# A change to a kernel

A Trainium2 kernel in Tile. Each change is traced through the code before it is run; then its result is given, and at the end why.

## The inputs

From the reference program:

~~~python
D_MODEL = 2048
BATCH = 1
SEQ = 512
DEPTH = 2
D_MIX = D_MODEL
SSD_WIDTH = D_MIX // 2
SSD_HEAD_DIM = 64
SSD_HEADS = SSD_WIDTH // SSD_HEAD_DIM
SSD_GROUPS = 2
SSD_STATE = 128
SSD_CONV = 4
SSD_CHUNK = 128
SSD_CONV_DIM = SSD_WIDTH + 2 * SSD_GROUPS * SSD_STATE
CFM_WIDTH = D_MIX // 4
CFM_KERNEL = 31
ATT_WIDTH = D_MIX // 4
ATT_HEAD_DIM = 64
ATT_V_DIM = 2 * ATT_HEAD_DIM
ATT_HEADS = ATT_WIDTH // ATT_V_DIM
Q_BLOCK = 128
ROPE_THETA = 10000.0
EPS = 1e-6
SPLIT_SIZES = (
    SSD_WIDTH,
    SSD_CONV_DIM,
    SSD_HEADS,
    CFM_WIDTH,
    CFM_WIDTH,
    CFM_WIDTH,
    ATT_HEADS * 2 * ATT_HEAD_DIM,
    ATT_HEADS * 2 * ATT_HEAD_DIM,
    ATT_HEADS * ATT_V_DIM,
    ATT_WIDTH,
)
D_IN = 6160
kernel_name = "hybrid_ssd_conformer_diffattn_parallel_heads"
_drawn_inputs = setup_inputs
def setup_inputs(seed: int = 0) -> dict:
    key = jax.random.key(seed)
    ks = jax.random.split(key, 24)
    f32 = jnp.float32
    nrm = lambda k, shape, s: jax.random.normal(k, shape, f32) * s
    u = jax.random.uniform(ks[6], (DEPTH, SSD_HEADS), f32)
    dt0 = jnp.exp(u * (math.log(0.1) - math.log(0.001)) + math.log(0.001))
    return {
        "x": nrm(ks[0], (BATCH, SEQ, D_MODEL), 1.0),
        "norm_w": 1.0 + nrm(ks[1], (DEPTH, D_MODEL), 0.02),
        "w_in": nrm(ks[2], (DEPTH, D_MODEL, D_IN), D_MODEL ** -0.5),
        "ssd_conv_w": nrm(ks[3], (DEPTH, SSD_CONV, SSD_CONV_DIM), SSD_CONV ** -0.5),
        "ssd_conv_b": nrm(ks[4], (DEPTH, SSD_CONV_DIM), 0.02),
        "ssd_dt_bias": dt0 + jnp.log(-jnp.expm1(-dt0)),
        "ssd_a_log": jnp.log(jax.random.uniform(ks[7], (DEPTH, SSD_HEADS), f32, 1.0, 16.0)),
        "ssd_d": 1.0 + nrm(ks[8], (DEPTH, SSD_HEADS), 0.1),
        "ssd_norm_w": 1.0 + nrm(ks[9], (DEPTH, SSD_WIDTH), 0.02),
        "cfm_conv_w": nrm(ks[10], (DEPTH, CFM_KERNEL, CFM_WIDTH), CFM_KERNEL ** -0.5),
        "cfm_conv_b": nrm(ks[11], (DEPTH, CFM_WIDTH), 0.02),
        "cfm_ln_w": 1.0 + nrm(ks[12], (DEPTH, CFM_WIDTH), 0.02),
        "cfm_ln_b": nrm(ks[13], (DEPTH, CFM_WIDTH), 0.02),
        "att_q_norm_w": 1.0 + nrm(ks[14], (DEPTH, ATT_HEAD_DIM), 0.02),
        "att_k_norm_w": 1.0 + nrm(ks[15], (DEPTH, ATT_HEAD_DIM), 0.02),
        "att_lambda_q1": nrm(ks[16], (DEPTH, ATT_HEAD_DIM), 0.1),
        "att_lambda_k1": nrm(ks[17], (DEPTH, ATT_HEAD_DIM), 0.1),
        "att_lambda_q2": nrm(ks[18], (DEPTH, ATT_HEAD_DIM), 0.1),
        "att_lambda_k2": nrm(ks[19], (DEPTH, ATT_HEAD_DIM), 0.1),
        "att_subln_w": 1.0 + nrm(ks[20], (DEPTH, ATT_V_DIM), 0.02),
        "w_out": nrm(ks[21], (DEPTH, D_MIX, D_MODEL), 0.5 * D_MIX ** -0.5),
    }
def setup_inputs(seed=0):
    import zlib
    import numpy as np
    out = dict(_drawn_inputs(seed))
    spreads = {}
    factors = {'norm_w': 3.501,
     'ssd_conv_b': 4.059,
     'ssd_norm_w': 5.877,
     'cfm_conv_b': 8.0,
     'cfm_ln_w': 8.0,
     'cfm_ln_b': 8.0,
     'att_q_norm_w': 8.0,
     'att_k_norm_w': 8.0,
     'att_lambda_q1': 2.979,
     'att_lambda_k1': 4.784,
     'att_lambda_q2': 6.321,
     'att_lambda_k2': 8.0,
     'att_subln_w': 8.0,
     'ssd_d': 42.695}
    for name, (base, spread) in spreads.items():
        noise = np.random.default_rng([zlib.crc32(name.encode()), seed]).standard_normal(out[name].shape)
        drawn = base * np.exp(spread * noise) if base else spread * noise
        out[name] = __import__('jax').numpy.asarray(drawn.astype(out[name].dtype))
    for name, factor in factors.items():
        out[name] = (out[name] * factor).astype(out[name].dtype)
    return out
~~~

## The kernel

This version passes the check below.

~~~python
import math
from contextlib import ExitStack, nullcontext
import concourse.bass as bass
import concourse.tile as tile
from concourse import mybir
from concourse._compat import with_exitstack
F32 = mybir.dt.float32
F32R = mybir.dt.float32r
AF = mybir.ActivationFunctionType
ALU = mybir.AluOpType
AX = mybir.AxisListType
P = 128
S = 512
D = 2048
KB = D // P
DEPTH = 2
EPS = 1e-6
NH = 16
NEG = -1e30
LEAD = 2000
PL0, PL1, CL, QL, AL0, AL1 = 1, 2, 2, 2, 3, 1
TCUT = (0, 6, 11, 16, 21, 24, 32)
CH_BC, CH_X0, CH_X1, CH_A, CH_G, CH_CZ, CH_Q, CH_K, CH_V, CH_AZ, CH_Z0, CH_Z1 = range(12)
CHUNK_COL = (2048, 1024, 1536, 2576, 3088, 3600, 4112, 4624, 5136, 5648, 0, 512)
PP_CW, PP_CB, PP_SN, PP_FW, PP_FB, PP_LW, PP_LB, PP_SL = 0, 48, 60, 68, 192, 196, 200, 204
PP_N = 205
RP_DTB, RP_AL, RP_QW, RP_KW, RP_LAM = 0, 16, 32, 96, 160
RP_N = 416
C_ID, C_TRI, C_STR, C_AM, C_ONE, C_DTS, C_ROPE = 0, 128, 256, 384, 512, 640, 656
C_N = 656 + 4 * 64
@with_exitstack
def kernel_body(
    ctx: ExitStack, tc: tile.TileContext, xT, nw, w_in, w_dt, w_out, pp, rp, dskip, consts, out
):
    nc = tc.nc
    ctx_pool = lambda name, bufs, **kw: ctx.enter_context(tc.tile_pool(name=name, bufs=bufs, **kw))
    cpool = ctx_pool("const", 1)
    big = ctx_pool("big", 1)
    wraw = ctx_pool("wraw", 2)
    wsp = ctx_pool("wsp", 4)
    work = ctx_pool("work", 4)
    small = ctx_pool("small", 3)
    lay = ctx_pool("lay", 1)
    dram = ctx_pool("dram", 1, space=bass.MemoryType.DRAM)
    ps_p = ctx_pool("ps_p", 4, space=bass.MemoryType.PSUM)
    ps_s = ctx_pool("ps_s", 4, space=bass.MemoryType.PSUM)
    V, A, G, T = nc.vector, nc.scalar, nc.gpsimd, nc.tensor
    urgent = lambda: tc.high_priority(2 * LEAD) if lead[0] else nullcontext()
    soon = lambda: tc.high_priority(LEAD)
    lead = [False]
    def rw():
        return work.tile([P, S + 4], F32, tag="rw", name="rw")[:, 0:S]
    def sa():
        return work.tile([P, S], F32, tag="sa", name="sa", bufs=3)
    def wt2():
        return work.tile([P, S], F32, tag="wT", name="wT", bufs=2)
    def psm():
        return ps_s.tile([P, S], F32, tag="ps_s", name="ps_s")
    def lt(shape, tag, dt=F32):
        return lay.tile(shape, dt, tag=tag, name=tag)
    blk = lambda n: slice(n * P, n * P + P)
    h8 = lambda ap: ap.rearrange("p (h d) -> p h d", h=8)
    v3 = lambda ap: ap.rearrange("p (a b) -> p a b", a=4)
    nwt = cpool.tile([P, DEPTH, KB], F32, name="nwt")
    cst = cpool.tile([P, C_N], F32, name="cst")
    ppt = cpool.tile([P, DEPTH, PP_N], F32, name="ppt")
    dsk = cpool.tile([P, DEPTH, 8], F32, name="dsk")
    epst = cpool.tile([P, 1], F32, name="epst")
    ident = cst[:, C_ID:C_ID + P]
    tri = cst[:, C_TRI:C_TRI + P]
    strict = cst[:, C_STR:C_STR + P]
    amask = cst[:, C_AM:C_AM + P]
    ones = cst[:, C_ONE:C_ONE + P]
    xh = [cpool.tile([P, S], F32R, name=f"xh{k}") for k in range(KB)]
    xl = [cpool.tile([P, S], F32R, name=f"xl{k}") for k in range(KB)]
    def split(hi, lo, src):
        A.copy(hi, src)
        V.tensor_tensor(lo, src, hi.bitcast(F32), ALU.subtract)
    sqx = [None]
    def put_x(k, src):
        split(xh[k], xl[k], src)
        if k == 0:
            sqx[0] = lt([P, S], "rb")
            A.activation(sqx[0], src, AF.Square)
        else:
            t = sa()
            A.activation(t, src, AF.Square)
            V.tensor_tensor(sqx[0], sqx[0], t, ALU.add)
    pace = [None]
    def weights(src, scales):
        with urgent():
            raw = wraw.tile([P, 2, S], F32, tag="wraw", name="wraw")
            nc.sync.dma_start(out=raw, in_=src)
            res = []
            for j in range(2):
                h = wsp.tile([P, S], F32R, tag="wh", name="wh")
                lo = wsp.tile([P, S], F32R, tag="wl", name="wl")
                if scales[j] is None:
                    split(h, lo, raw[:, j, :])
                else:
                    A.activation(h, raw[:, j, :], AF.Copy, scale=scales[j])
                    pace[0] = V.scalar_tensor_tensor(lo, raw[:, j, :], scales[j], h.bitcast(F32), ALU.mult,
                                                     ALU.subtract).ins
                res.append((h, lo))
        return res
    clock, queue = [0], []
    def after(n, fn):
        queue.append((clock[0] + n, fn))
    def paced(fn):
        with tc.issue_after(pace[0]):
            fn()
    def ahead(fn):
        def run():
            with soon():
                fn()
        return run
    def tick():
        clock[0] += 1
        due = [q for q in queue if q[0] <= clock[0]]
        queue[:] = [q for q in queue if q[0] > clock[0]]
        with soon():
            for _, fn in due:
                fn()
    def project(src, order, act, scales, cm, jobs=(), pre=None):
        banks = [ps_p.tile([P, S], F32, tag="ps_p", name="ps_p") for _ in range(4)]
        N = KB // 2
        for n, kk in enumerate(order):
            tick()
            if pre:
                pre(kk)
            wt = weights(src[kk], scales[2 * kk:2 * kk + 2])
            order_jb = [(j, b) for j in range(2) for b in range(4)]
            if n == N - 1:
                order_jb.sort(key=lambda jb: jb[1])
            for j, b in order_jb:
                k = 2 * kk + j
                first, last = n == 0 and j == 0, n == N - 1 and j == 1
                h, lo = wt[j]
                ah, al = act[k]
                c = blk(b)
                if cm:
                    T.matmul(banks[b], h[:, c], ah, start=first, stop=False)
                    T.matmul(banks[b], h[:, c], al, start=False, stop=False)
                    T.matmul(banks[b], lo[:, c], ah, start=False, stop=last)
                else:
                    T.matmul(banks[b], ah[:, c], h, start=first, stop=False)
                    T.matmul(banks[b], ah[:, c], lo, start=False, stop=False)
                    T.matmul(banks[b], al[:, c], h, start=False, stop=last)
            for job in jobs[len(jobs) * n // N:len(jobs) * (n + 1) // N]:
                job()
        return banks
    def rsqrt_bcast(acc, n, tag):
        ps = psm()
        T.matmul(ps, ones, acc, start=True, stop=True)
        r = lt([P, S], tag)
        A.activation(r, ps, AF.Sqrt, scale=1.0 / n, bias=epst)
        V.reciprocal(r, r)
        return r
    nc.sync.dma_start(out=nwt, in_=nw)
    V.memset(epst, EPS)
    def load_params():
        nc.sync.dma_start(out=cst, in_=consts)
        nc.sync.dma_start(out=ppt, in_=pp)
        for l in range(DEPTH):
            for half in range(2):
                nc.sync.dma_start(out=dsk[half * 64:half * 64 + 64, l, :], in_=dskip[l, half].partition_broadcast(64))
    def load_x(kk):
        if kk == 4:
            load_params()
        for k in (2 * kk, 2 * kk + 1):
            t = big.tile([P, S], F32, tag=f"xs{k}" if k < 8 else "vp"[(k - 8) // 4] + f"{k % 4}", name=f"xraw{k}")
            nc.sync.dma_start(out=t, in_=xT[k])
            put_x(k, t)
    late = []
    for l in range(DEPTH):
        lam_init = 0.8 - 0.6 * math.exp(-0.3 * l)
        col = lambda c, l=l: ppt[:, l, c:c + 1]
        rpt = lt([P, RP_N], "rpt")
        row = lambda c, n, rpt=rpt: rpt[:, c:c + n]
        xact = [(xh[k], xl[k]) for k in range(KB)]
        in_scales = [nwt[:, l, k:k + 1] for k in range(KB)]
        def in_proj(ch, cm, jobs=(), pre=None, l=l, xact=xact, in_scales=in_scales):
            return project([w_in[l, ch, kk] for kk in range(KB // 2)], range(KB // 2), xact, in_scales, cm, jobs, pre)
        psd = psm()
        wdp = []
        def dt_prep(l=l, wdp=wdp, rpt=rpt, in_scales=in_scales):
            nc.sync.dma_start(out=rpt, in_=rp[l].partition_broadcast(P))
            wd = lt([P, KB, 16], "wd")
            nc.sync.dma_start(out=wd, in_=w_dt[l])
            for q in range(4):
                t = big.tile([P, 4, P], F32R, tag=f"o{q}", name="wdp")
                V.memset(t[:, :, 32:P].bitcast(F32), 0.0)
                for j in range(4):
                    k = 4 * q + j
                    A.activation(t[:, j, 0:16], wd[:, k, :], AF.Copy, scale=in_scales[k])
                    V.scalar_tensor_tensor(t[:, j, 16:32], wd[:, k, :], in_scales[k], t[:, j, 0:16].bitcast(F32),
                                           ALU.mult, ALU.subtract)
                    wdp.append(t[:, j, :])
        def dt_mm(n, wdp=wdp, psd=psd):
            for k in (2 * n, 2 * n + 1):
                T.matmul(psd, wdp[k], xh[k], start=(k == 0), stop=False)
                T.matmul(psd, wdp[k], xl[k], start=False, stop=(k == KB - 1))
        rstd_t = lt([P, 4], "rstd_t")
        rstd = lt([P, S], "rstd")
        def x_stats(rstd=rstd, rstd_t=rstd_t):
            ps = psm()
            T.matmul(ps, ones, sqx[0], start=True, stop=True)
            A.activation(rstd, ps, AF.Sqrt, scale=1.0 / D, bias=epst)
            V.reciprocal(rstd, rstd)
            ps = psm()
            for t in range(4):
                T.matmul(ps[:, t:t + 1], sqx[0][:, blk(t)], ones[:, 0:1], start=True, stop=True)
            A.activation(rstd_t, ps[:, 0:4], AF.Sqrt, scale=1.0 / D, bias=epst)
            V.reciprocal(rstd_t, rstd_t)
        def first_pre(kk, l=l, x_stats=x_stats):
            if l == 0:
                load_x(kk)
            if kk == (7, 5)[l]:
                x_stats()
        lmul = lt([P, 2], "lmul")
        def lam_job(row=row, lam_init=lam_init):
            lm = small.tile([P, 2, 64], F32, tag="lm", name="lm", bufs=1)
            lam = row(RP_LAM, 256).rearrange("p (a b d) -> p a b d", a=2, b=2)
            V.tensor_tensor(lm, lam[:, :, 0, :], lam[:, :, 1, :], ALU.mult)
            ls = small.tile([P, 2], F32, tag="ls", name="ls", bufs=1)
            V.tensor_reduce(ls, lm, AX.X, ALU.add)
            A.activation(ls, ls, AF.Exp)
            V.memset(lmul[:, 0:1], 1.0)
            V.tensor_tensor(lmul[:, 1:2], ls[:, 1:2], ls[:, 0:1], ALU.subtract)
            V.tensor_scalar(lmul[:, 1:2], lmul[:, 1:2], lam_init, None, ALU.subtract)
        banks = in_proj(CH_BC, True, late + [dt_prep] + [lambda n=n: dt_mm(n) for n in range(8)] + [lam_job], first_pre)
        late = []
        lead[0] = True
        def evac(banks, pad=0, rstd=rstd):
            res = []
            with urgent():
                for b in banks:
                    t = work.tile([P, S + 4], F32, tag="rw", name="rw")
                    if pad:
                        V.memset(t[:, 0:pad], 0.0)
                    V.tensor_tensor(t[:, pad:pad + S], b, rstd, ALU.mult)
                    res.append(t)
            return res
        sm64 = lambda tag: lt([P, 4, 16], tag)
        dt, s1, s2, s3, a_t, acs, dec, cdec = (sm64(n) for n in ("dt", "s1", "s2", "s3", "a_t", "acs", "dec", "cdec"))
        acr = [None]
        dtr = [lt([32, S], "rc")]
        V.tensor_copy(dtr[0], psd[0:32, :])
        def dt_post(dtr=dtr, rstd_t=rstd_t, row=row, dt=dt, s1=s1, s2=s2, s3=s3, a_t=a_t):
            ps = psm()
            for t in range(4):
                T.matmul(ps[:, t * 16:t * 16 + 16], dtr[0][:, blk(t)], cst[0:32, C_DTS:C_DTS + 16], start=True, stop=True)
            V.tensor_tensor(dt, v3(ps[:, 0:64]), rstd_t.unsqueeze(2).broadcast_to([P, 4, 16]), ALU.mult)
            V.tensor_tensor(dt, dt, row(RP_DTB, 16).unsqueeze(1).broadcast_to([P, 4, 16]), ALU.add)
            V.scalar_tensor_tensor(s1, dt, -1.0, dt, ALU.mult, ALU.max)
            A.activation(s1, s1, AF.Exp, scale=-1.0)
            V.tensor_scalar(s2, s1, 2.0, None, ALU.add)
            V.reciprocal(s2, s2)
            V.tensor_tensor(s1, s1, s2, ALU.mult)
            V.tensor_tensor(s2, s1, s1, ALU.mult)
            V.tensor_scalar(s3, s2, 1.0 / 17.0, None, ALU.mult)
            for c in (15.0, 13.0, 11.0, 9.0, 7.0, 5.0, 3.0):
                V.scalar_tensor_tensor(s3, s3, 1.0 / c, s2, ALU.add, ALU.mult)
            V.tensor_scalar(s1, s1, 2.0, None, ALU.mult)
            V.scalar_tensor_tensor(s3, s3, 1.0, s1, ALU.add, ALU.mult)
            V.scalar_tensor_tensor(dt, dt, 0.0, s3, ALU.max, ALU.add)
            ea = lt([P, 16], "ea")
            A.activation(ea, row(RP_AL, 16), AF.Exp)
            V.scalar_tensor_tensor(a_t, dt, -1.0, ea.unsqueeze(1).broadcast_to([P, 4, 16]), ALU.mult, ALU.mult)
            after(3, dt_sums)
        def dt_sums(a_t=a_t, acs=acs, dec=dec, cdec=cdec, acr=acr):
            af = a_t.rearrange("p a b -> p (a b)")
            ps = psm()
            T.matmul(ps[:, 0:64], tri, af, start=True, stop=True)
            T.matmul(ps[:, 64:128], strict, af, start=True, stop=True)
            T.matmul(ps[:, 128:192], ones, af, start=True, stop=True)
            V.tensor_copy(acs, v3(ps[:, 0:64]))
            A.activation(dec, v3(ps[:, 64:128]), AF.Exp)
            A.activation(cdec, v3(ps[:, 128:192]), AF.Exp)
            ps = psm()
            for c in range(4):
                T.matmul(ps[0:16, blk(c)], a_t[:, c, :], tri, start=True, stop=True)
            r = lt([16, S], "rc")
            A.copy(r, ps[0:16, :])
            acr[0] = dram.tile([16, S], F32, name="acr")
            G.dma_start(out=acr[0], in_=r)
        def conv4(raw, ci, dst, col=col):
            w = lambda j: col(PP_CW + 4 * ci + j)
            V.tensor_scalar(dst, raw[:, 3:3 + S], w(3), None, ALU.mult)
            for j in range(3):
                V.scalar_tensor_tensor(dst, raw[:, j:j + S], w(j), dst, ALU.mult, ALU.add)
            A.activation(dst, dst, AF.Silu, bias=col(PP_CB + ci))
        raws = evac(banks, 3)
        bc = [big.tile([P, S], F32, tag=f"v{i}", name=f"bc{i}") for i in range(4)]
        bT, cT = bc[0:2], bc[2:4]
        jobs = [ahead(dt_post)] + [lambda i=i, raws=raws, bc=bc, conv4=conv4: conv4(raws[i], 8 + i, bc[i]) for i in range(4)]
        xs = [None] * 8
        st, cbm, xdt = [None] * 2, [None] * 2, [[None] * 4, [None] * 4]
        def ssd_start(g, bT=bT, cT=cT, st=st, cbm=cbm):
            st[g] = big.tile([P, 4, S], F32, tag=("kT", "qT")[g], name=f"st{g}")
            ps = psm()
            for c in range(3):
                T.transpose(ps[:, blk(c)], bT[g][:, blk(c)], ident)
            A.copy(st[g][:, 3, 0:3 * P], ps[:, 0:3 * P])
            ps = psm()
            for c in range(4):
                T.matmul(ps[:, blk(c)], bT[g][:, blk(c)], cT[g][:, blk(c)], start=True, stop=True)
            cbm[g] = lt([P, S], f"tab{g}")
            V.tensor_tensor(v3(cbm[g]), v3(ps), tri.unsqueeze(1).broadcast_to([P, 4, P]), ALU.mult)
        def ssd_chunk(g, c, xs=xs, st=st, xdt=xdt, dt=dt, dec=dec, cdec=cdec):
            bt8 = lambda t3: t3[:, c, 8 * g:8 * g + 8].unsqueeze(2).broadcast_to([P, 8, 64])
            ps = psm()
            for j in range(4):
                T.transpose(ps[:, blk(j)], xs[4 * g + j][:, blk(c)], ident)
            t = big.tile([P, S], F32, tag=f"p{c}", name=f"xdt{c}")
            V.tensor_tensor(h8(t), h8(ps), bt8(dt), ALU.mult)
            xdt[g][c] = t
            if c == 3:
                return
            dsx = sa()
            V.tensor_tensor(h8(dsx), h8(t), bt8(dec), ALU.mult)
            def state():
                ps = psm()
                T.matmul(ps, st[g][:, 3, blk(c)], dsx, start=True, stop=True)
                if c == 0:
                    A.copy(st[g][:, 0, :], ps)
                else:
                    V.tensor_tensor(h8(st[g][:, c, :]), h8(st[g][:, c - 1, :]), bt8(cdec), ALU.mult)
                    V.tensor_tensor(st[g][:, c, :], st[g][:, c, :], ps, ALU.add)
            after(CL, state)
        def ssd_pair(i, l=l, xs=xs, st=st, xdt=xdt, cbm=cbm, cT=cT, acs=acs, acr=acr):
            g, j = i // 4, i % 4
            ms = [big.tile([P, S], F32, tag=f"o{2 * (i % 2) + half}", name="m") for half in range(2)]
            e = wt2()
            for half in range(2):
                r = acr[0][2 * i + half]
                G.dma_start(out=ms[half], in_=r.partition_broadcast(P))
                G.dma_start(out=e[half * 64:half * 64 + 64, P:S], in_=r[P:S].partition_broadcast(64))
            def decays():
                for half in range(2):
                    m = ms[half]
                    for c in range(4):
                        V.tensor_scalar(m[:, blk(c)], m[:, blk(c)], acs[:, c, 2 * i + half:2 * i + half + 1], 0.0,
                                        ALU.subtract, ALU.min)
                    A.activation(m, m, AF.Exp)
                    V.tensor_tensor(m, m, cbm[g], ALU.mult)
                A.activation(e[:, P:S], e[:, P:S], AF.Exp)
            def sums():
                yd = psm()
                for half in range(2):
                    hh = (2 * i + half) % 8 * 64
                    for c in range(4):
                        T.matmul(yd[half * 64:half * 64 + 64, blk(c)], xdt[g][c][:, hh:hh + 64], ms[half][:, blk(c)],
                                 start=True, stop=True)
                V.scalar_tensor_tensor(xs[i], xs[i], dsk[:, l, i:i + 1], yd, ALU.mult, ALU.add)
                yo = psm()
                for c in range(1, 4):
                    T.matmul(yo[:, blk(c)], st[g][:, c - 1, blk(j)], cT[g][:, blk(c)], start=True, stop=True)
                V.tensor_tensor(e[:, P:S], e[:, P:S], yo[:, P:S], ALU.mult)
                V.tensor_tensor(xs[i][:, P:S], xs[i][:, P:S], e[:, P:S], ALU.add)
            after(PL0, decays)
            after(PL0 + PL1, sums)
        def conv_x(i, raws, xs=xs, conv4=conv4):
            xs[i] = big.tile([P, S], F32, tag=f"xs{i}", name=f"xs{i}")
            conv4(raws[i % 4], i, xs[i])
        def ssd_jobs(g):
            jb = [lambda: ssd_start(g)] + [lambda c=c: ssd_chunk(g, c) for c in range(4)]
            for i in range(4 * g, 4 * g + 4):
                jb += [lambda i=i: ssd_pair(i)]
            return jb
        banks = in_proj(CH_X0, True, jobs)
        raws = evac(banks, 3)
        g0 = [lambda i=i, raws=raws: conv_x(i, raws) for i in range(4)] + ssd_jobs(0)
        banks = in_proj(CH_X1, True, g0[0:8])
        raws = evac(banks, 3)
        g1 = [lambda i=i, raws=raws: conv_x(i, raws) for i in range(4, 8)] + ssd_jobs(1)
        u, ca = [], []
        banks = in_proj(CH_A, True, g0[8:] + g1[0:4])
        with urgent():
            for i in range(4):
                t = big.tile([P, 30 + S], F32, tag=f"u{i}", name=f"u{i}")
                V.memset(t[:, 0:30], 0.0)
                V.tensor_tensor(t[:, 30:30 + S], banks[i], rstd, ALU.mult)
                u.append(t)
        banks = in_proj(CH_G, True, g1[4:])
        raws = evac(banks)
        def cfm_u(raws=raws, u=u):
            for i in range(4):
                t = raws[i][:, 0:S]
                A.activation(t, t, AF.Sigmoid)
                V.tensor_tensor(u[i][:, 30:30 + S], u[i][:, 30:30 + S], t, ALU.mult)
        def cfm_taps(i, lo, hi, u=u, ca=ca, col=col):
            w = lambda j: col(PP_FW + 31 * i + j)
            if lo == 0:
                ca.append(big.tile([P, S], F32, tag=f"ca{i}", name=f"ca{i}"))
                V.tensor_scalar(ca[i], u[i][:, 30:30 + S], w(30), col(PP_FB + i), ALU.mult, ALU.add)
                lo = 1
            for j in range(lo - 1, hi - 1):
                V.scalar_tensor_tensor(ca[i], u[i][:, j:j + S], w(j), ca[i], ALU.mult, ALU.add)
        taps = [lambda i=i, lo=lo: paced(lambda: cfm_taps(i, lo, min(31, lo + 4))) for i in range(4) for lo in range(0, 31, 4)]
        def cfm_norm(ca=ca, col=col):
            mean = sa()
            V.tensor_tensor(mean, ca[0], ca[1], ALU.add)
            V.tensor_tensor(mean, mean, ca[2], ALU.add)
            V.tensor_tensor(mean, mean, ca[3], ALU.add)
            after(1, lambda: cfm_var(mean))
        def cfm_var(mean, ca=ca):
            ps = psm()
            T.matmul(ps, ones, mean, start=True, stop=True)
            mb = sa()
            A.activation(mb, ps, AF.Copy, scale=1.0 / 512)
            sqa = sa()
            for i in range(4):
                V.tensor_tensor(ca[i], ca[i], mb, ALU.subtract)
                if i == 0:
                    A.activation(sqa, ca[i], AF.Square)
                else:
                    t = sa()
                    A.activation(t, ca[i], AF.Square)
                    V.tensor_tensor(sqa, sqa, t, ALU.add)
            after(2, lambda: cfm_scale(sqa))
        def cfm_scale(sqa, ca=ca, col=col):
            rl = rsqrt_bcast(sqa, 512, "rl")
            for i in range(4):
                V.tensor_tensor(ca[i], ca[i], rl, ALU.mult)
                A.activation(ca[i], ca[i], AF.Silu, scale=col(PP_LW + i), bias=col(PP_LB + i))
        tabs = [None, None]
        def qk_tab(n, row=row, tabs=tabs):
            rpw = (RP_QW, RP_KW)[n]
            tb = lt([P, 4, 4, 32], f"tab{n}")
            rope = cst[:, C_ROPE:C_ROPE + 256].rearrange("p (t c d) -> p t c d", t=4, c=2)
            for m_, (cs, wh) in enumerate(((0, 0), (1, 1), (0, 1), (1, 0))):
                V.tensor_tensor(tb[:, :, m_, :], rope[:, :, cs, :],
                                row(rpw + 32 * wh, 32).unsqueeze(1).broadcast_to([P, 4, 32]), ALU.mult)
            tabs[n] = tb
        def evac_t(banks, rstd_t=rstd_t):
            res = []
            with urgent():
                for t in range(4):
                    x_ = rw()
                    A.activation(x_, banks[t], AF.Copy, scale=rstd_t[:, t:t + 1])
                    res.append(x_)
            return res
        qk = [None, None]
        def qk_norm(n, t, x_, tabs=tabs, qk=qk):
            if t == 0:
                qk[n] = big.tile([P, 4, S], F32, tag=("qT", "kT")[n], name=("qT", "kT")[n])
            sq = sa()
            A.activation(sq, x_, AF.Square)
            r = small.tile([P, 8], F32, tag="r8", name="r8")
            V.tensor_reduce(r, h8(sq), AX.X, ALU.add)
            A.activation(r, r, AF.Sqrt, scale=1.0 / 64, bias=epst)
            V.reciprocal(r, r)
            x3 = h8(x_)
            V.tensor_tensor(x3, x3, r.unsqueeze(2).broadcast_to([P, 8, 64]), ALU.mult)
            tab = lambda m_: tabs[n][:, t, m_:m_ + 1, :].broadcast_to([P, 8, 32])
            q_ = sa()
            q3, s3_ = h8(q_), h8(sq)
            lo_, hi_ = slice(0, 32), slice(32, 64)
            V.tensor_tensor(q3[:, :, lo_], x3[:, :, lo_], tab(0), ALU.mult)
            V.tensor_tensor(s3_[:, :, lo_], x3[:, :, hi_], tab(1), ALU.mult)
            V.tensor_tensor(q3[:, :, hi_], x3[:, :, hi_], tab(2), ALU.mult)
            V.tensor_tensor(s3_[:, :, hi_], x3[:, :, lo_], tab(3), ALU.mult)
            V.tensor_tensor(q3[:, :, lo_], q3[:, :, lo_], s3_[:, :, lo_], ALU.subtract)
            V.tensor_tensor(q3[:, :, hi_], q3[:, :, hi_], s3_[:, :, hi_], ALU.add)
            def turn():
                ps = psm()
                for h in range(4):
                    T.transpose(ps[:, blk(h)], q_[:, blk(h)], ident)
                A.copy(qk[n][:, :, blk(t)], v3(ps))
            after(QL, turn)
        tp = [taps[a:b] for a, b in zip(TCUT, TCUT[1:])]
        mix = lambda a, b: [x for n in range(max(len(a), len(b))) for x in
                            (a[len(a) * n // max(len(a), len(b)):len(a) * (n + 1) // max(len(a), len(b))]
                             + b[len(b) * n // max(len(a), len(b)):len(b) * (n + 1) // max(len(a), len(b))])]
        banks = in_proj(CH_Q, False, [cfm_u] + [lambda: qk_tab(0), lambda: qk_tab(1)] + tp[0])
        xq = evac_t(banks)
        banks = in_proj(CH_K, False, mix([ahead(lambda t=t, xq=xq: qk_norm(0, t, xq[t])) for t in range(4)], tp[1]))
        xk = evac_t(banks)
        banks = in_proj(CH_V, False, mix([ahead(lambda t=t, xk=xk: qk_norm(1, t, xk[t])) for t in range(4)], tp[2]))
        v = []
        with urgent():
            for t in range(4):
                vt = big.tile([P, S], F32, tag=f"v{t}", name=f"v{t}")
                A.activation(vt, banks[t], AF.Copy, scale=rstd_t[:, t:t + 1])
                v.append(vt)
        o = [None] * 4
        osq = lambda: big.tile([P, S], F32, tag="osq", name="osq")
        def att(qb, h, qk=qk, v=v, o=o, lmul=lmul):
            qT, kT = qk
            n, d0 = (qb + 1) * P, qb * P
            if h == 0:
                o[qb] = big.tile([P, S], F32, tag=f"o{qb}", name=f"o{qb}")
            pt = []
            sm = small.tile([P, 2], F32, tag="sm", name="sm")
            for half in range(2):
                hp = slice(half * 64, half * 64 + 64)
                ps = psm()
                T.matmul(ps[:, 0:n], qT[hp, h, d0:d0 + P], kT[hp, h, 0:n], start=True, stop=True)
                V.tensor_tensor(ps[:, d0:n], ps[:, d0:n], amask, ALU.add)
                mx = small.tile([P, 1], F32, tag="mx", name="mx")
                V.tensor_reduce(mx, ps[:, 0:n], AX.X, ALU.max)
                V.tensor_scalar(mx, mx, -0.125, None, ALU.mult)
                p_ = big.tile([P, S], F32, tag=("p0", "p2", "p4")[(4 * qb + h) % 3] if half == 0 else ("p1", "p3")[h % 2], name="p_")
                A.activation(p_[:, 0:n], ps[:, 0:n], AF.Exp, scale=0.125, bias=mx, accum_out=sm[:, half:half + 1])
                pt.append(p_)
            V.reciprocal(sm, sm)
            V.tensor_tensor(sm, sm, lmul, ALU.mult)
            V.tensor_scalar(pt[0][:, 0:n], pt[0][:, 0:n], sm[:, 0:1], None, ALU.mult)
            V.scalar_tensor_tensor(pt[0][:, 0:n], pt[1][:, 0:n], sm[:, 1:2], pt[0][:, 0:n], ALU.mult, ALU.add)
            after(AL0, lambda: att_turn(qb, h, pt[0]))
        osum = lt([P, 4, 4], "osum")
        def att_turn(qb, h, w):
            n = (qb + 1) * P
            ps = psm()
            for kb in range(qb + 1):
                T.transpose(ps[:, blk(kb)], w[:, blk(kb)], ident)
            wT = wt2()
            A.copy(wT[:, 0:n], ps[:, 0:n])
            after(AL1, lambda: att_o(qb, h, wT))
        def att_o(qb, h, wT, v=v, o=o, osum=osum):
            ps = psm()
            for kb in range(qb + 1):
                T.matmul(ps[:, 0:P], wT[:, blk(kb)], v[kb][:, blk(h)], start=(kb == 0), stop=(kb == qb))
            A.copy(o[qb][:, blk(h)], ps[:, 0:P])
            if h == 3:
                sq = osq()
                A.activation(sq, o[qb], AF.Square)
                V.tensor_reduce(osum[:, qb, :], v3(sq), AX.X, ALU.add)
                if qb == 3:
                    att_norm()
        def att_norm(osum=osum, o=o):
            A.activation(osum, osum, AF.Sqrt, scale=1.0 / P, bias=epst)
            V.reciprocal(osum, osum)
            for qb in range(4):
                V.tensor_tensor(v3(o[qb]), v3(o[qb]), osum[:, qb, :].unsqueeze(2).broadcast_to([P, 4, P]), ALU.mult)
        steps = [ahead(lambda n=n: att(n // 4, n % 4)) for n in range(16)]
        sqy = [None]
        def silus(raws):
            for t in raws:
                A.activation(t[:, 0:S], t[:, 0:S], AF.Silu)
        def gate(i, t, xs=xs, sqy=sqy):
            t = t[:, 0:S]
            V.tensor_tensor(xs[i], xs[i], t, ALU.mult)
            if i == 0:
                sqy[0] = lt([P, S], "rc")
                A.activation(sqy[0], xs[i], AF.Square)
            else:
                A.activation(t, xs[i], AF.Square)
                V.tensor_tensor(sqy[0], sqy[0], t, ALU.add)
        ry = [None]
        yact = [None] * 16
        def ssd_out(i, xs=xs, ry=ry, yact=yact):
            t = wt2()
            V.tensor_tensor(t, xs[i], ry[0], ALU.mult)
            hi = big.tile([P, S], F32R, tag=f"{'vp'[i // 4]}{i % 4}", name=f"ysh{i}")
            lo = big.tile([P, S], F32R, tag=f"xs{i}", name=f"ysl{i}")
            split(hi, lo, t)
            yact[i] = (hi, lo)
        def ssd_rms(ry=ry, sqy=sqy):
            ry[0] = rsqrt_bcast(sqy[0], 1024, "rb")
        banks = in_proj(CH_Z0, True, mix(steps[0:8], tp[3]))
        raws = evac(banks)
        banks = in_proj(CH_Z1, True, mix(steps[8:], [lambda raws=raws: silus(raws)]
                                         + [lambda i=i, raws=raws: gate(i, raws[i]) for i in range(4)] + tp[4]))
        raws = evac(banks)
        banks = in_proj(CH_AZ, False, [lambda raws=raws: silus(raws)]
                        + [lambda i=i, raws=raws: gate(4 + i, raws[i]) for i in range(4)] + tp[5] + [ssd_rms])
        yah = big.tile([P, 4, S], F32R, tag="qT", name="yah")
        yal = big.tile([P, 4, S], F32R, tag="kT", name="yal")
        zs = []
        with urgent():
            for t in range(4):
                z = rw()
                A.activation(z, banks[t], AF.Silu, scale=rstd_t[:, t:t + 1])
                zs.append(z)
        def att_out(t, zs=zs, o=o, yah=yah, yal=yal):
            V.tensor_tensor(zs[t], zs[t], o[t], ALU.mult)
            def turn():
                ps = psm()
                for h in range(4):
                    T.transpose(ps[:, blk(h)], zs[t][:, blk(h)], ident)
                split(yah[:, :, blk(t)], yal[:, :, blk(t)], v3(ps))
            after(1, turn)
        for h in range(4):
            yact[12 + h] = (yah[:, h, :], yal[:, h, :])
        banks = in_proj(CH_CZ, True, [cfm_norm] + [lambda t=t: att_out(t) for t in range(4)]
                        + [lambda i=i: ssd_out(i) for i in range(8)])
        raws = evac(banks)
        def cfm_out(i, raws=raws, ca=ca, yact=yact):
            t = raws[i][:, 0:S]
            V.tensor_tensor(t, t, ca[i], ALU.mult)
            hi = big.tile([P, S], F32R, tag=f"u{i}", name=f"ych{i}")
            lo = big.tile([P, S], F32R, tag=f"ca{i}", name=f"ycl{i}")
            split(hi, lo, t)
            yact[8 + i] = (hi, lo)
        cjobs = [lambda raws=raws: silus(raws)] + [lambda i=i: cfm_out(i) for i in range(4)]
        sls = lt([P, 1], "sls")
        V.tensor_scalar(sls, col(PP_SL), 1.0 - lam_init, None, ALU.mult)
        out_scales = [col(PP_SN + i) for i in range(8)] + [None] * 4 + [sls] * 4
        jobs = cjobs
        for dc in range(4):
            ts = []
            def res(k, ts=ts):
                t = rw()
                V.tensor_tensor(t, xh[k].bitcast(F32), xl[k].bitcast(F32), ALU.add)
                ts.append(t)
            jobs = [lambda k=4 * dc + b, res=res: res(k) for b in range(4)] + jobs if dc else jobs + [lambda k=b, res=res: res(k) for b in range(4)]
            banks = project([w_out[l, dc, kk] for kk in range(KB // 2)], (0, 1, 2, 3, 6, 7, 4, 5), yact, out_scales, True, jobs)
            jobs = []
            for b in range(4):
                k = 4 * dc + b
                with urgent():
                    V.tensor_tensor(ts[b], ts[b], banks[b], ALU.add)
                if l == DEPTH - 1:
                    nc.sync.dma_start(out=out[k], in_=ts[b])
                else:
                    jobs.append(lambda k=k, t=ts[b]: put_x(k, t))
        late = jobs
def _consts():
    import numpy as np
    i = np.arange(P)
    c = np.zeros((P, C_N), np.float32)
    c[:, C_ID:C_ID + P] = np.eye(P)
    c[:, C_TRI:C_TRI + P] = i[:, None] <= i[None, :]
    c[:, C_STR:C_STR + P] = i[:, None] > i[None, :]
    c[:, C_AM:C_AM + P] = np.where(i[None, :] <= i[:, None], 0.0, NEG)
    c[:, C_ONE:C_ONE + P] = 1.0
    h = np.arange(16)
    c[h, C_DTS + h] = 1.0
    c[h + 16, C_DTS + h] = 1.0
    inv = (1.0 / (np.float32(10000.0) ** (np.arange(0, 64, 2, dtype=np.float32) / np.float32(64)))).astype(np.float32)
    ang = (np.arange(S, dtype=np.float32)[:, None] * inv[None, :]).astype(np.float64)
    rope = np.stack([np.cos(ang), np.sin(ang)], 1).astype(np.float32)
    c[:, C_ROPE:] = rope.reshape(4, P, 64).transpose(1, 0, 2).reshape(P, 256)
    return c
def kernel(**inputs):
    import numpy as np
    import concourse.bacc as bacc
    from concourse.bass_utils import run_bass_kernel_spmd
    a = {k: np.asarray(v) for k, v in inputs.items()}
    L = DEPTH
    w_in = a["w_in"]
    cols = np.stack([w_in[:, :, c:c + S] for c in CHUNK_COL], 1)
    by_k = lambda w: np.ascontiguousarray(
        w.reshape(L, w.shape[1], KB // 2, 2, P, S).transpose(0, 1, 2, 4, 3, 5))
    blocks = lambda v: v.reshape(L, -1, P).transpose(2, 0, 1)
    taps = lambda w: w.reshape(L, w.shape[1], -1, P).transpose(3, 0, 2, 1).reshape(P, L, -1)
    pp = np.concatenate([
        taps(a["ssd_conv_w"]), blocks(a["ssd_conv_b"]), blocks(a["ssd_norm_w"]),
        taps(a["cfm_conv_w"]), blocks(a["cfm_conv_b"]), blocks(a["cfm_ln_w"]), blocks(a["cfm_ln_b"]),
        blocks(a["att_subln_w"])], axis=2)
    rp = np.concatenate([a[n] for n in (
        "ssd_dt_bias", "ssd_a_log", "att_q_norm_w", "att_k_norm_w",
        "att_lambda_q1", "att_lambda_k1", "att_lambda_q2", "att_lambda_k2")], axis=1)
    arrays = {
        "xT": np.ascontiguousarray(a["x"].reshape(S, KB, P).transpose(1, 2, 0)),
        "nw": np.ascontiguousarray(blocks(a["norm_w"])),
        "w_in": by_k(cols),
        "w_dt": np.ascontiguousarray(w_in[:, :, 2560:2576].reshape(L, KB, P, 16).transpose(0, 2, 1, 3)),
        "w_out": by_k(a["w_out"].reshape(L, D, 4, S).transpose(0, 2, 1, 3)),
        "pp": np.ascontiguousarray(pp),
        "rp": np.ascontiguousarray(rp),
        "dskip": np.ascontiguousarray(a["ssd_d"].reshape(L, 8, 2).transpose(0, 2, 1)),
        "consts": _consts(),
    }
    nc = bacc.Bacc("TRN2", target_bir_lowering=False, num_devices=1)
    args = [nc.dram_tensor(n, v.shape, mybir.dt.from_np(v.dtype), kind="ExternalInput").ap() for n, v in arrays.items()]
    out = nc.dram_tensor("out", (KB, P, S), F32, kind="ExternalOutput").ap()
    with tile.TileContext(nc) as tc, tc.manual_schedule(engines={mybir.EngineType.PE}):
        kernel_body(tc, *args, out)
    r = run_bass_kernel_spmd(nc, [arrays], core_ids=[0])
    got = r.results[0]["out"]
    return np.ascontiguousarray(np.asarray(got).reshape(D, S).T).reshape(1, S, D)
~~~

## The check

Each version is built for the chip and then run in the instruction-level simulator with its race detector on. The run must end, and the outputs must be finite and agree with the reference within bounds. A version can fail by a data race, a semaphore race, a deadlock, NaN or inf, wrong values, a read of memory that it has not written, or a refusal by the build. The simulator fills memory that was never written with NaN and refuses most reads of bytes that still belong to an earlier tile. Tile gives a tile its slot at its first write; tiles of one tag take their slots in the order in which the code first writes them, while other ready work may be reordered; a deadlock over slots is found when the kernel is built.

## Change 1, to the kernel above

~~~diff
--- before.py
+++ after.py
@@ -485,23 +485,37 @@
                 A.activation(vt, banks[t], AF.Copy, scale=rstd_t[:, t:t + 1])
                 v.append(vt)
         o = [None] * 4
-        osq = lambda: big.tile([P, S], F32, tag="osq", name="osq")
-        def att(qb, h, qk=qk, v=v, o=o, lmul=lmul):
-            qT, kT = qk
+        parts = [None] * 4
+        def head(h, qk=qk, parts=parts):
+            for half in range(2):
+                own, other = slice(half * 64, half * 64 + 64), slice(64 - half * 64, 128 - half * 64)
+                q_, k_ = qk[0][own, h, :], qk[1][own, h, :]
+                qs = lt([P, S], ("rb", "rl")[half], F32R)
+                kh = lt([P, S], f"kh{half}", F32R)
+                kl = lt([P, S], f"tab{half}", F32R)
+                A.copy(kh[own, :], k_)
+                A.copy(qs[own, :], q_)
+                A.copy(kh[other, :], k_)
+                V.tensor_tensor(qs[other, :], q_, qs[own, :].bitcast(F32), ALU.subtract)
+                V.tensor_tensor(kl[own, :], k_, kh[own, :].bitcast(F32), ALU.subtract)
+                V.tensor_tensor(kl[other, :], k_, kh[own, :].bitcast(F32), ALU.subtract)
+                parts[half] = (qs, kh, kl)
+        def att(qb, h, o=o, lmul=lmul, parts=parts):
             n, d0 = (qb + 1) * P, qb * P
             if h == 0:
                 o[qb] = big.tile([P, S], F32, tag=f"o{qb}", name=f"o{qb}")
             pt = []
             sm = small.tile([P, 2], F32, tag="sm", name="sm")
             for half in range(2):
-                hp = slice(half * 64, half * 64 + 64)
+                qs, kh, kl = parts[half]
                 ps = psm()
-                T.matmul(ps[:, 0:n], qT[hp, h, d0:d0 + P], kT[hp, h, 0:n], start=True, stop=True)
+                T.matmul(ps[:, 0:n], qs[:, d0:d0 + P], kh[:, 0:n], start=True, stop=False)
+                T.matmul(ps[:, 0:n], qs[:, d0:d0 + P], kl[:, 0:n], start=False, stop=True)
                 V.tensor_tensor(ps[:, d0:n], ps[:, d0:n], amask, ALU.add)
                 mx = small.tile([P, 1], F32, tag="mx", name="mx")
                 V.tensor_reduce(mx, ps[:, 0:n], AX.X, ALU.max)
                 V.tensor_scalar(mx, mx, -0.125, None, ALU.mult)
-                p_ = big.tile([P, S], F32, tag=("p0", "p2", "p4")[(4 * qb + h) % 3] if half == 0 else ("p1", "p3")[h % 2], name="p_")
+                p_ = big.tile([P, S], F32, tag=("p0", "p2", "p4")[(4 * h + qb) % 3] if half == 0 else ("p1", "p3")[qb % 2], name="p_")
                 A.activation(p_[:, 0:n], ps[:, 0:n], AF.Exp, scale=0.125, bias=mx, accum_out=sm[:, half:half + 1])
                 pt.append(p_)
             V.reciprocal(sm, sm)
@@ -524,7 +538,7 @@
                 T.matmul(ps[:, 0:P], wT[:, blk(kb)], v[kb][:, blk(h)], start=(kb == 0), stop=(kb == qb))
             A.copy(o[qb][:, blk(h)], ps[:, 0:P])
             if h == 3:
-                sq = osq()
+                sq = sa()
                 A.activation(sq, o[qb], AF.Square)
                 V.tensor_reduce(osum[:, qb, :], v3(sq), AX.X, ALU.add)
                 if qb == 3:
@@ -534,7 +548,11 @@
             V.reciprocal(osum, osum)
             for qb in range(4):
                 V.tensor_tensor(v3(o[qb]), v3(o[qb]), osum[:, qb, :].unsqueeze(2).broadcast_to([P, 4, P]), ALU.mult)
-        steps = [ahead(lambda n=n: att(n // 4, n % 4)) for n in range(16)]
+        def att_step(n):
+            if n % 4 == 0:
+                head(n // 4)
+            after(1, lambda: att(n % 4, n // 4))
+        steps = [ahead(lambda n=n: att_step(n)) for n in range(16)]
         sqy = [None]
         def silus(raws):
             for t in raws:
~~~

### Trace

1. Hunks in order.
 - `osq` is removed (tag "osq", 2048 B per partition). `parts` and `head(h)` are added: they read `qk[0]` and `qk[1]`, and write `qs` (tags "rb", "rl"), `kh` (new tags "kh0", "kh1") and `kl` (tags "tab0", "tab1"), all F32R.
 - `att` takes its operands from `parts` and issues two accumulating matmuls per half into one `psm()` bank.
 - The `p_` tag index changes from `4*qb+h` to `4*h+qb`, and from `h%2` to `qb%2`.
 - The squares in `att_o` go to `sa()`.
 - `att_step(n)` calls `head(n // 4)` when `n % 4 == 0` and queues `att(n % 4, n // 4)` one tick later.

2. Does the algebra hold? For half 0, `own` is 0:64 and `other` is 64:128. `qs` holds q_hi over q_lo, `kh` holds k_hi twice and `kl` holds k_lo twice. The two K=128 products add to (q_hi+q_lo)·(k_hi+k_lo). For half 1, `other` is `slice(0, 64)`, so the layout is mirrored in `qs`, where the order of the halves does not matter because `kh` and `kl` repeat. The values are right once q and k are complete.

3. Are the operands legal? `V.tensor_tensor(qs[other, :], q_, qs[own, :].bitcast(F32), ...)` has both SBUF inputs on `own`, so they start in the same quadrant, which avoids the hazard the Trainium skill describes for two VectorE inputs in different quadrants (VectorE page). Only the output moves by 64 partitions. Both matmuls write at most 512 fp32 columns, `start=True` then `start=False`, in one bank that no other open group shares. Nothing here is refused.

4. Does SBUF still fit? In bytes per partition, with each tile padded to 32:
 - const: 128+3648+1664+64+32+65536 = 71072.
 - big: 21 tags × 2048 = 43008, qT and kT 16384, u 4×2176 = 8704, ca 8192; 76288 without osq.
 - wraw 8192, wsp 16384, work 8320+6144+4096 = 18560, small 832.
 - lay: 1664+1024+6×2048+32+32+2048+64+64+32, plus 4096 for kh; 21344.
 The total is 212672, against 208 KiB = 212992, the figure the Trainium skill gives as usable (SBUF page, where it is approximate). The sum fits by a small margin, so removing "osq" matters.

5. Who writes the bytes that `head(0)` reads, and when? `k_ = qk[1][own, h, :]` spans all 512 columns. Each block of 128 columns is written by `turn` through `A.copy(qk[n][:, :, blk(t)], v3(ps))`, queued with `after(QL, turn)`, QL = 2. The old `att(0, 0)` read `kT[hp, h, 0:n]` with n = 128, so only block 0 was needed at the first step. Now block 3 is needed there. The ticks have to be counted.

6. The K normalisation runs in the jobs of CH_V: `mix` of 4 qk_norm jobs and `tp[2]`, which is taps[11:16], 5 jobs. With a maximum of 5, the slices of a are 0:0, 0:1, 1:2, 2:3, 3:4. The list is b0, a0, b1, a1, b2, a2, b3, a3, b4: nine jobs.
 `jobs[9*n//8 : 9*(n+1)//8]` gives job 5 (a2) at n=5, job 6 at n=6, and jobs 7 and 8 (a3, b4) at n=7. Let c be the clock at CH_V n=7.
 - a2, `qk_norm(1, 2)`, runs at c-2; its turn is due at c, at the head of n=7. Block 2 is written in time.
 - a3, `qk_norm(1, 3)`, runs at c, after that tick; its turn is due at c+2.
 `tick()` is called once per n, so c+1 is CH_Z0 n=0 and c+2 is CH_Z0 n=1. No tick lies between the projections.

7. When is `head(0)` issued? CH_Z0 takes `mix(steps[0:8], tp[3])` with `tp[3]` = taps[16:21], 5 jobs. The first slice gives a[0:1] and b[0:0], so the list starts a0, a1, b0. Thirteen jobs: n=0 takes jobs[0:1], that is `att_step(0)`. It calls `head(0)` at once, in clock c+1; only `att` is delayed by `after(1, ...)`.
 So `head(0)` is traced one tick before the turn that writes `qk[1][:, :, 384:512]`. Dependencies are built from the traced order: the later `A.copy` becomes a write after the read, not its source. Priority (`ahead`, `soon`) cannot reverse that.

8. What do those bytes hold? `qk[1]` has tag "kT" in pool `big`, bufs=1, and its slot was held by `st[0]` (tag `("kT", "qT")[g]`, g=0). `head(0)` reads slice h=0, columns 384:512, bytes that `st[0][:, 0, :]` filled by `A.copy(st[g][:, 0, :], ps)` and that the new tile has not written. The reads are `A.copy(kh[own, :], k_)`, `A.copy(kh[other, :], k_)` and the two subtractions for `kl`. This is a read of bytes that still belong to an earlier tile, met at the first head of layer 0.

9. Is the q side also affected? The Q blocks are normalised in CH_K's jobs, with turns due at the latest by the second tick of CH_V, well before Z0. `qk[0]` is complete. Heads 1 to 3 come at steps 4, 8 and 12, after c+2, so they see complete k. Only `head(0)` is early, in both layers.

10. Slot order of the reused tags. "tab1" is last read by `qk_norm(1, 3)`, traced before `head(0)`. `att(3, 0)` is queued at n=3 and runs at the n=4 tick, before `head(1)` at the n=4 job, so "rb", "rl", "kh" and "tab" are not replaced too early. `ssd_rms` ("rb") runs at AZ n=7 and `cfm_scale` ("rl") in CZ, after `att(3, 3)` at AZ n=0. No cycle appears.

11. The p tags: p0, p2 and p4 rotate per step, `att_turn` comes 3 ticks later and is queued before the third following `att`, so it is traced first. `osum` is filled in the order qb 0..3 at h=3, and `att_norm` follows at qb=3. These close.

12. Weighing: the early read of k block 3 holds on every schedule, since it comes from traced order. The tight space sum is only a small risk of an earlier refusal. The bytes do not count as never written: an earlier tile wrote them. The forecast is a refused read of stale bytes in `head(0)`.

Verdict before the run: it reads memory that it has not written, or goes out of bounds (chance of passing: 4 in 100).

### Result

The version read memory that it had not written, or went out of bounds.

~~~text
RuntimeError: Attempt to read data for sbuf tensor kT_3094 (id: 486) accessed memory that's potentially conflicting with
  - st0_1192 (line 300, id: 218)
~~~

## Trying a fix

Steps 7 and 8 found this fault. The message's `kT_3094` is the `qk[1]` tile that `head(0)` reads too early, and `st0_1192` is the earlier holder of tag "kT". Queueing `head` with `after(1, ...)` puts it behind the last k `turn`, yet before its `att`.

~~~diff
--- before.py
+++ after.py
@@ -551,5 +551,5 @@
         def att_step(n):
             if n % 4 == 0:
-                head(n // 4)
+                after(1, lambda: head(n // 4))
             after(1, lambda: att(n % 4, n // 4))
         steps = [ahead(lambda n=n: att_step(n)) for n in range(16)]
~~~

At the tick of CH_Z0 n=1 the queue holds `turn`, then `head(0)`, then `att(0, 0)`, so all four k blocks are written first. Later heads follow `att(3, h)` of the previous head, since each block runs one step. No tile or byte is added, and "rb", "rl" and "qT"/"kT" are reused only later. The remaining risk is a hidden fault in the partition-shifted copies or in slot order, which looks small. Chance of passing: 88 in 100.

The patched version passed the check.

The pass confirms that the moved `head` closes the early read and that no second fault that the check can see was hidden behind it; the patched version was not run on a chip. The patch cures the fault. It gives up the tick between `head` and its first `att` for all four heads, although only `head(0)` was early. Starting the `steps` jobs one iteration later in CH_Z0 would be another place to mend.

## Why change 1 failed

A read is ordered only behind writes issued before it; one issued later is ordered behind the read. The rule comes from building dependencies in traced order. Before the change `att(0, 0)` read only `kT[hp, h, 0:n]` with n = 128, and block 3 was first needed at step 12. A chip (not run) would be harmed: `kh` and `kl` would keep state values as k, and `att(3, 0)` multiplies by them.

The trace in hindsight. The forecast was right. Steps 5 to 8 decided it, and their counts hold on recount. Step 4 adds up again to 212672 bytes, narrowly below the usable space of about 208 KiB, and the doubt in step 12 about a refusal for space is settled: the version was built and ran up to the read. Step 9's claim that `head(0)` is early in the second layer too follows from the same loop, but the failing run did not show it. The findings of no cycle in steps 10 and 11 agree with the patched version's pass in the simulator.

To carry over. When a change replaces block-by-block reads of a tile with one copy of the whole tile, find the tick at which the last block's delayed writer is issued and check that the copy is issued after it, counting across the boundary between projections.
